# A change to a kernel

A Trainium2 kernel in Tile. Each change is traced through the code before it is run; then its result is given, and at the end why.

## The inputs

From the reference program:

~~~python
D_MODEL = 1024
BATCH = 1
SEQ = 1024
DEPTH = 1
N_META = 16
BLOCK = 128
WINDOW = 128
HEAD_DIM = 64
A_HEADS = D_MODEL // 256
A_V_DIM = 2 * HEAD_DIM
A_WIDTH = A_HEADS * A_V_DIM
B_HEADS = D_MODEL // 128
B_KV_HEADS = max(1, B_HEADS // 4)
B_GROUP = B_HEADS // B_KV_HEADS
B_WIDTH = B_HEADS * HEAD_DIM
D_FF = -(-8 * D_MODEL // (3 * 256)) * 256
EPS = 1e-6
QA_W = A_HEADS * 2 * HEAD_DIM
KA_W = A_HEADS * 2 * HEAD_DIM
VA_W = A_WIDTH
QB_W = B_WIDTH
KB_W = B_KV_HEADS * HEAD_DIM
VB_W = B_KV_HEADS * HEAD_DIM
GATE_W = D_MODEL
PROJ_W = QA_W + KA_W + VA_W + QB_W + KB_W + VB_W + 2 * GATE_W
kernel_name = "hybrid_diffattn_swa_gated_encoder"
_drawn_inputs = setup_inputs
def setup_inputs(seed: int = 0) -> dict:
    key = jax.random.key(seed)
    ks = jax.random.split(key, 20)
    def w(k, shape, fan_in):
        return jax.random.normal(k, shape, jnp.float32) * (fan_in ** -0.5)
    def gain(k, shape):
        return 1.0 + 0.02 * jax.random.normal(k, shape, jnp.float32)
    return {
        "x": jax.random.normal(ks[0], (BATCH, SEQ, D_MODEL), jnp.float32),
        "meta_tokens": jax.random.normal(ks[1], (N_META, D_MODEL), jnp.float32),
        "norm_mix": gain(ks[2], (DEPTH, D_MODEL)),
        "w_in": w(ks[3], (DEPTH, D_MODEL, PROJ_W), D_MODEL),
        "lambda_q1": 0.1 * jax.random.normal(ks[4], (DEPTH, HEAD_DIM), jnp.float32),
        "lambda_k1": 0.1 * jax.random.normal(ks[5], (DEPTH, HEAD_DIM), jnp.float32),
        "lambda_q2": 0.1 * jax.random.normal(ks[6], (DEPTH, HEAD_DIM), jnp.float32),
        "lambda_k2": 0.1 * jax.random.normal(ks[7], (DEPTH, HEAD_DIM), jnp.float32),
        "subln_gain": gain(ks[8], (DEPTH, A_V_DIM)),
        "sink_logits": 0.5 * jax.random.normal(ks[9], (DEPTH, B_HEADS), jnp.float32),
        "w_branch_a": w(ks[10], (DEPTH, A_WIDTH, D_MODEL), A_WIDTH),
        "w_branch_b": w(ks[11], (DEPTH, B_WIDTH, D_MODEL), B_WIDTH),
        "w_out": w(ks[12], (DEPTH, D_MODEL, D_MODEL), D_MODEL),
        "norm_ffn": gain(ks[13], (DEPTH, D_MODEL)),
        "w_ff_gate": w(ks[14], (DEPTH, D_MODEL, D_FF), D_MODEL),
        "w_ff_up": w(ks[15], (DEPTH, D_MODEL, D_FF), D_MODEL),
        "w_ff_down": w(ks[16], (DEPTH, D_FF, D_MODEL), D_FF),
        "norm_final": gain(ks[17], (D_MODEL,)),
    }
def setup_inputs(seed=0):
    import zlib
    import numpy as np
    out = dict(_drawn_inputs(seed))
    spreads = {}
    factors = {'norm_mix': 3.231,
     'lambda_k1': 3.904,
     'lambda_q2': 4.143,
     'subln_gain': 6.242,
     'sink_logits': 64.0,
     'norm_ffn': 3.974,
     'norm_final': 8.264}
    for name, (base, spread) in spreads.items():
        noise = np.random.default_rng([zlib.crc32(name.encode()), seed]).standard_normal(out[name].shape)
        drawn = base * np.exp(spread * noise) if base else spread * noise
        out[name] = __import__('jax').numpy.asarray(drawn.astype(out[name].dtype))
    for name, factor in factors.items():
        out[name] = (out[name] * factor).astype(out[name].dtype)
    return out
~~~

## The kernel

This version passes the check below. Parts that the changes do not touch are left out, as marked.

~~~python
from contextlib import ExitStack
from itertools import chain
import concourse.bass as bass
import concourse.tile as tile
from concourse import mybir
from concourse.masks import make_identity
from concourse._compat import with_exitstack
F32 = mybir.dt.float32
F32R = mybir.dt.float32r
BF16 = mybir.dt.bfloat16
I32 = mybir.dt.int32
AF = mybir.ActivationFunctionType
ALU = mybir.AluOpType
AX = mybir.AxisListType
PSUM = bass.MemoryType.PSUM
DRAM = bass.MemoryType.DRAM
P = 128
S = 1024
D = 1024
NM = 16
L = S + NM
DC = D // P
NT = S // P
HD = 64
AH = 4
BH = 8
BG = 2
FF = 2816
NF = FF // P
EPS = 1e-6
LAMBDA_INIT = 0.2
FAR = 1e32
SC = 5
N_WAIT = 3
PP2 = 2
COMBINE_POOL = (0, 1, 2, 3)
SLOTS = "sgsgsngsgsstntnt"
S_BUFS = (2, 2)
AT_BUFS = 2
G_BUFS = 2
GK_BUFS = 3
GR_BUFS = 5
GO_BUFS = 4
HOLD = 30
GT_BUFS = 4
WB_BUFS = 5
G_HEAD = 10
G_FIRST = 4
G_LAST = 4
QK_BUFS = 3
W_BUFS = 2
X_BUFS = 2
T_LAG = 1
V_AT = 2
E_STEPS = 1
OP_BUFS = 8
RING_RAW = 5
PAD = 96
P_BUFS = 7
S_TMP = 2
C_BUFS = 8
STAGGER = 3
NJ = NF // 2
SCHED = dict(schedule_with_timeline_sim=True)
C_QA, C_KA, C_VA, C_QB, C_KB, C_VB, C_GA, C_GB = 0, 512, 1024, 1536, 2048, 2176, 2304, 3328
@with_exitstack
def encoder_block(ctx: ExitStack, tc: tile.TileContext, x, meta, norm_mix, w_in, lq1, lk1, lq2, lk2,
# ... lines 68 to 73 left out
    def f32(ap):
        return ap.bitcast(F32)
    def pool(name, side="left", space=None, bufs=1):
        kw = {} if space is None else {"space": space}
        if space is not DRAM:
            kw["reuse_waits"] = "tile"
        cm = tc.tile_pool(name=name, bufs=bufs, side=side, **kw)
        p = cm.__enter__()
        return p, lambda: cm.__exit__(None, None, None)
# ... lines 83 to 85 left out
    def bank(p, tag, name, bufs):
        return p.tile([P, 512], F32, tag=tag, name=name, bufs=bufs)
    qa_d = [dram.tile([2, P, S], F32, name=f"qa_d{h}") for h in range(AH)]
    ka_d = [dram.tile([2, P, L], F32, name=f"ka_d{h}") for h in range(AH)]
    va_d = [dram.tile([P, 2, 9, P], F32, name=f"va_d{h}") for h in range(AH)]
    g_d = [dram.tile([P, S], F32, name=f"g_d{i}") for i in range(16)]
    ts_d = {p: dram.tile([P, 2, 4, 512], F32, name=f"ts_d{p}") for p in (5, 6, 7, 4)}
    ws_d = [dram.tile([P, 4, 4, P], F32, name=f"ws_d{k}") for k in range(8)]
    ya_d = [dram.tile([P, S], F32, name=f"ya_d{h}") for h in range(4)]
    yb_d = [dram.tile([2 * P, S], F32, name=f"yb_d{g}") for g in range(BG)]
    ident = const.tile([P, P], F32, name="ident")
    make_identity(nc, ident)
    ones = const.tile([P, 1], F32, name="ones")
    nc.gpsimd.memset(ones, 1.0)
    neg_half = const.tile([P, 4], F32, name="neg_half")
    nc.gpsimd.memset(neg_half, -0.5)
    def split(hi, lo, src, lo_eng):
        nc.scalar.activation(hi, src, AF.Copy)
        lo_eng.tensor_tensor(lo, src, f32(hi), ALU.subtract)
    def rstd_of(ss, n, parts, name):
        r = small.tile([P, 1], F32, tag="rstd", name=name)
        nc.gpsimd.tensor_scalar(r[:parts], ss, 1.0 / n, EPS, ALU.mult, ALU.add)
        nc.gpsimd.tensor_tensor(r[:parts], r[:parts], neg_half[:parts, 0:1], ALU.pow)
        return r
    def row(p, src, n, name):
        t = p.tile([P, n], F32, name=name, bufs=1)
        nc.sync.dma_start(t, src.broadcast_to([P, n]))
        return t
    def normed(p, src, parts, gain, name, tag="xn", bufs=2, on_pool=False):
        xn = p.tile([P, D], F32, tag=tag, name=f"xn_{name}", bufs=bufs)
        ss = small.tile([P, 1], F32, tag="ss", name=f"ss_{name}")
        nc.scalar.activation(xn[:parts], src, AF.Square, accum_out=ss[:parts])
        r = rstd_of(ss[:parts], D, parts, f"rstd_{name}")
        if on_pool:
            nc.gpsimd.tensor_scalar(xn[:parts], src, r[:parts], 1.0, ALU.mult, ALU.mult)
            nc.gpsimd.tensor_tensor(xn[:parts], xn[:parts], gain[:parts], ALU.mult)
        else:
            nc.vector.scalar_tensor_tensor(xn[:parts], src, r[:parts], gain[:parts], ALU.mult, ALU.mult)
        return xn
    def transposed(pp, xn, parts, hi, lo, at, name):
        for b in range(2):
            pt = pp(f"ptn_{name}_{b}").rearrange("p (c t) -> p c t", c=4)
            for c in range(4):
                k = 4 * b + c
                nc.tensor.transpose(pt[:, c, :parts], xn[:parts, k * P:(k + 1) * P], ident[:parts, :parts])
            h = hi[:, 4 * b:4 * b + 4, at:at + parts]
            nc.scalar.activation(h, pt[:, :, :parts], AF.Copy)
            nc.vector.tensor_tensor(lo[:, 4 * b:4 * b + 4, at:at + parts], pt[:, :, :parts], f32(h), ALU.subtract)
# ... lines 134 to 139 left out
    def pp_bank(name):
        return bank(psum1, "pp", name, 3 if psum1 is not psum2 else PP2)
    hT_hi = hpool.tile([P, DC, L], F32R, name="hT_hi")
    hT_lo = hpool.tile([P, DC, L], F32R, name="hT_lo")
    Q_CHUNKS = [(0, 512), (512, 512)]
    A_CHUNKS = [(0, 392), (392, 392), (784, 256)]
    KB_CHUNKS = [(0, 256), (256, 256), (512, 256), (768, 272)]
    QB_CHUNKS = [(0, 256), (256, 256), (512, 256), (768, 256)]
    K_CHUNKS = [(0, 384), (384, 384), (768, 272)]
    queue = []
    def prep(col, name, p=None, lo_eng=None):
        w = wpool.tile([P, DC, P], F32, tag="w", name=f"w_{name}", bufs=2)
# ... lines 152 to 156 left out
        if p:
            both = p.tile([P, 2, DC, P], F32R, tag="k0", name=f"wb_{name}", bufs=1)
            wh, wl = both[:, 0], both[:, 1]
        else:
            wh = wpool.tile([P, DC, P], F32R, tag="wh", name=f"wh_{name}", bufs=W_BUFS)
            wl = wpool.tile([P, DC, P], F32R, tag="wl", name=f"wl_{name}", bufs=W_BUFS)
# ... lines 163 to 173 left out
    def ensure(n):
        while order and len(prepped) < n:
            col = order.pop(0)
            prepped[col] = prep(col, f"c{col[0] if isinstance(col, tuple) else col}", lo_eng=nc.vector if col in on_vector else None)
    turning_v = []
    def project_steps(col, chunks, name, evac):
        wh, wl = prepped.pop(col)
        terms = [(wh, hT_hi), (wh, hT_lo), (wl, hT_hi)]
        for at, n in chunks:
            ps = pp_bank(f"pp_{name}_{at}")
            for c in range(DC):
                for i, (a, b) in enumerate(terms):
                    nc.tensor.matmul(ps[:, :n], a[:, c, :], b[:, c, at:at + n],
                                     start=(c == 0 and i == 0), stop=(c == DC - 1 and i == 2))
                if c == DC - 1:
                    evac(ps[:, :n], at, n)
                yield
    def project(col, chunks, name, evac):
        ensure(1)
        for i, _ in enumerate(project_steps(col, chunks, name, evac)):
            if i % DC == V_AT and turning_v:
                next(turning_v[0], None)
        ensure(W_BUFS - 1)
    def evac_split(scale, consume):
        def run(ps, at, n):
            st = stage.tile([P, 2, 512], F32R, tag="qk", name="qk_stage", bufs=QK_BUFS)
            hi, lo = st[:, 0, :n], st[:, 1, :n]
            if scale is None:
                nc.scalar.activation(hi, ps, AF.Copy)
                nc.vector.tensor_tensor(lo, ps, f32(hi), ALU.subtract)
            else:
                nc.scalar.activation(hi, ps, AF.Copy, scale=scale)
                nc.vector.scalar_tensor_tensor(lo, ps, scale, f32(hi), ALU.mult, ALU.subtract)
            consume(f32(st), at, n)
        return run
    def project_v(col, name, evac):
        vt = vtpool.tile([P, L + NM], F32, tag="vt", name=f"vt_{name}", bufs=1)
        project(col, K_CHUNKS, name, lambda ps, at, n: nc.scalar.copy(vt[:, at:at + n], ps))
        nc.vector.tensor_copy(vt[:, L:L + NM], vt[:, S:L])
        def turn():
            for b in range(3):
                nb = 4 if b < 2 else 1
                kp = P if b < 2 else 2 * NM
                pt = pp_bank(f"pv_{name}_{b}").rearrange("p (c t) -> p c t", c=4)
                for i in range(nb):
                    k = 4 * b + i
                    nc.tensor.transpose(pt[:kp, i, :], vt[:, k * P:k * P + kp], ident)
                evac(pt[:kp, :nb, :], 4 * b, nb, kp)
                yield
        turning_v[:] = [turn()]
    def flush_v():
        for g in turning_v:
            for _ in g:
                pass
    lowpool, close_low = pool("lowpool")
    for tag, size in (("k1", 2304), ("k0", 2080)):
        lowpool.tile([P, size], F32, tag=tag, name=f"{tag}_first", bufs=1)
    vtpool, close_vt = pool("vtpool")
    bpool, close_bpool = pool("bpool")
    kb = [(bpool if g else lowpool).tile([P, 2, NT, 144], F32R, tag=("k1", "kb")[g], name=f"kb{g}", bufs=1) for g in range(BG)]
    vb = [(bpool if g else vtpool).tile([P, 9, P], F32R, tag=("q1", "vb")[g], name=f"vb{g}", bufs=1) for g in range(BG)]
    mds = [bpool.tile([P, 4, P], F32, name=f"bmd{i}") for i in range(2)]
# ... lines 236 to 238 left out
    def kb_consume(st, at, n):
        b0, nb = at // P, n // P
        for g in range(BG):
            rows = slice(64 * g, 64 * g + 64)
            for hl in range(2):
                for var, dst in ((0, slice(64 * hl, 64 * hl + 64)), (1, slice(64 - 64 * hl, 128 - 64 * hl))):
                    nc.sync.dma_start(f32(kb[g])[dst, var, b0:b0 + nb, 0:P],
                                      st[rows, hl, :nb * P].rearrange("p (b k) -> p b k", k=P))
                    if n % P:
                        nc.sync.dma_start(f32(kb[g])[dst, var, :, P:144],
                                          st[rows, hl, nb * P:n].unsqueeze(1).broadcast_to([64, NT, NM]))
    def vb_evac(pt, k0, nb, kp):
        for g in range(BG):
            src = pt[:, :, 64 * g:64 * g + 64]
            hi = vb[g][:kp, k0:k0 + nb, 0:64]
            lo = vb[g][:kp, k0:k0 + nb, 64:128]
            nc.scalar.activation(hi, src, AF.Copy)
            nc.vector.tensor_tensor(lo, src, f32(hi), ALU.subtract)
    def new_qb(g):
        return bpool.tile([P, 4, S], F32R, tag="qb", name=f"qb{g}", bufs=1)
    def qb_steps(g, qb, jj):
        j = 2 * g + jj
        def consume(st, at, n):
            for par in range(2):
                for hl in range(2):
                    nc.sync.dma_start(f32(qb)[64 * hl:64 * hl + 64, 2 * jj + par, at:at + n],
                                      st[64 * par:64 * par + 64, hl, :n])
        return project_steps(C_QB + j * P, QB_CHUNKS if j < 2 else Q_CHUNKS, f"qb{j}", evac_split(qbs[:, j:j + 1], consume))
    def project_qb(g, qb):
        for jj in range(2):
            ensure(1)
            for _ in qb_steps(g, qb, jj):
                pass
            ensure(W_BUFS - 1)
    def attend_b(g, t, qb):
# ... lines 274 to 276 left out
        W = nb * 144
        j0 = b0 - t + 1
        tb = tbx[:, j0:j0 + nb, :].rearrange("p j k -> p (j k)")
        st = bpool.tile([P, 4, 432], F32, tag="bs", name=f"bs_{nm}", bufs=2)
        mn = small.tile([P, 4], F32, tag="bmn", name=f"bmn_{nm}")
        dn = small.tile([P, 4], F32, tag="bdn", name=f"bdn_{nm}")
        es = small.tile([P, 4], F32, tag="bes", name=f"bes_{nm}")
# ... lines 284 to 304 left out
        def finish():
            py = bank(psum1, "by", f"bpy_{nm}", 1)
            blocks = [(k, P, (k - b0) * 144) for k in range(b0, b1)] + [(8, P, (t - b0) * 144 + P)]
            for k, kp, o in blocks:
# ... lines 309 to 311 left out
                tr = bpool.tile([P, 2, 4, P], F32R, tag="btr", name=f"btr_{nm}_{k}", bufs=4)
# ... lines 313 to 315 left out
                for hl in range(2 if k < 8 else 1):
                    nc.tensor.matmul(py, vb[g][:kp, k, :], tr[:kp, hl].rearrange("p r t -> p (r t)"),
                                     start=(k == b0 and hl == 0), stop=(k == 8))
            y1 = bpool.tile([64, 512], F32, tag="by1", name=f"by1_{nm}", bufs=2)
            nc.scalar.copy(y1, py[64:128])
# ... lines 321 to 325 left out
    qbs = acon.tile([P, 4], F32, name="qbs")
# ... lines 327 to 329 left out
    gmix = bpool.tile([P, D], F32, tag="bys", name="gmix", bufs=1)
    xts, xns, done, early = {}, {}, [], []
    def load_x(t):
        xts[t] = bpool.tile([P, D], F32, tag="btr", name=f"x_{t}", bufs=4)
        if t < NT:
            nc.sync.dma_start(xts[t], x[t * P:(t + 1) * P, :])
        else:
            nc.sync.dma_start(xts[t][:NM], meta)
    def norm_x(t):
        parts = P if t < NT else NM
        i = len(done)
        done.append(t)
        p, tag, bufs = (vtpool, "vt", 1) if i % 3 == 2 else (bpool, "bs", 2)
        xns[t] = normed(p, xts.pop(t)[:parts], parts, gmix, f"a{t}", tag=tag, bufs=bufs)
    def turn_x(t):
        parts = P if t < NT else NM
        transposed(lambda name: bank(psum1, ("bt", "bs")[t % 2], name, 2), xns.pop(t), parts, hT_hi, hT_lo, t * P, f"a{t}")
    def advance(n):
        while n > 0 and early:
            g, left = early[0]
            next(g)
            n -= 1
            if left == 1:
                early.pop(0)
            else:
                early[0] = (g, left - 1)
    zeros = bpool.tile([P, 512], BF16, tag="by1", name="zeros", bufs=2)
# ... lines 357 to 369 left out
    zeros = bpool.tile([P, 512], BF16, tag="by1", name="zeros", bufs=2)
    nc.vector.tensor_scalar(zeros, xn0[:, 0:512], 0.0, None, ALU.mult)
    for _ in range(7):
        nc.tensor.matmul(idle, zeros[:, 0:P], zeros, start=True, stop=True)
# ... lines 374 to 410 left out
    dist = acon.tile([P, 1920], F32, name="dist")
    tbx = acon.tile([P, 3, 144], F32, name="tbx")
    for i in range(2):
        cols = slice(960 * i, 960 * i + 960)
        it = bpool.tile([P, 960], I32, tag="btr", name=f"it{i}", bufs=4)
        nc.gpsimd.iota(it, [[-1, 960]], base=896 - 960 * i, channel_multiplier=1)
        nc.vector.tensor_copy(dist[:, cols], it)
        neg = bpool.tile([P, 960], F32, tag="btr", name=f"neg{i}", bufs=4)
        nc.vector.tensor_scalar(neg, dist[:, cols], -1.0, None, ALU.mult)
        nc.vector.tensor_tensor(dist[:, cols], dist[:, cols], neg, ALU.max)
    far = bpool.tile([P, 384], F32, tag="btr", name="far", bufs=4)
    win = dist[:, 768:1152]
    nc.vector.tensor_scalar(far, win, 128.5, FAR, ALU.is_gt, ALU.mult)
    nc.vector.tensor_tensor(tbx[:, :, 0:P], win.rearrange("p (j k) -> p j k", j=3),
                            far.rearrange("p (j k) -> p j k", j=3), ALU.max)
    for j in range(3):
        nc.gpsimd.memset(tbx[:, j, P:144], 0.0 if j == 1 else FAR)
    far_a = acon.tile([P, 1], F32, name="far_a")
    nc.gpsimd.memset(far_a, 3e38)
    gsub = acon.tile([P, 1], F32, name="gsub")
    nc.sync.dma_start(gsub, subln.rearrange("o p -> p o"), allow_slow_non_contiguous=True)
    nc.vector.tensor_scalar(gsub, gsub, 1.0 - LAMBDA_INIT, None, ALU.mult)
    sinkb = acon.tile([P, BH], F32, name="sinkb")
    nc.sync.dma_start(sinkb, sink.broadcast_to([P, BH]))
    nsink = acon.tile([P, BH], F32, name="nsink")
    nc.vector.tensor_scalar(nsink, sinkb, -1.0, None, ALU.mult)
    neglam = acon.tile([P, 1], F32, name="neglam")
    lam_in = bpool.tile([P, 4, HD], F32, tag="by1", name="lam_in", bufs=2)
    for i, v in enumerate((lq1, lk1, lq2, lk2)):
        nc.sync.dma_start(lam_in[:, i, :], v.broadcast_to([P, HD]))
    lam_p = bpool.tile([P, 2, HD], F32, tag="bys", name="lam_p", bufs=1)
    nc.vector.tensor_tensor(lam_p, lam_in[:, 0::2, :], lam_in[:, 1::2, :], ALU.mult)
    lam_s = acon.tile([P, 2], F32, name="lam_s")
    nc.vector.tensor_reduce(lam_s, lam_p, AX.X, ALU.add)
    nc.scalar.activation(lam_s, lam_s, AF.Exp)
    nc.vector.tensor_scalar(neglam, lam_s[:, 1:2], lam_s[:, 0:1], LAMBDA_INIT, ALU.subtract, ALU.subtract)
    first_b = [attend_b(0, t, qb) for t in range(2)]
    project_v(C_VB, "vb", vb_evac)
    flush_v()
    def quad(hl, kh, half):
        return (hT_hi, hT_lo)[hl][:, 4 * kh:4 * kh + 4, half * 512:half * 512 + 512]
    tpool, close_tpool = pool("tpool", "right")
    def token_sums(c):
        tt = nc.gpsimd.tensor_tensor
        def new(name):
            return tpool.tile([P, 512], F32, tag="ta", name=f"ta{name}_{c}", bufs=3)
        def part(hl, kh, half):
            return f32(quad(hl, kh, half)[:, c])
        def keep(p, src):
            to = tpool.tile([P, 2, 512], F32R, tag="to", name=f"to{p}_{c}", bufs=2)
            split(to[:, 0], to[:, 1], src, nc.vector)
            nc.sync.dma_start(ts_d[p][:, :, c, :], f32(to))
        t1, low = new(1), new("l1")
        tt(t1, part(0, 0, 1), part(0, 0, 0), ALU.subtract)
        tt(low, part(1, 0, 1), part(1, 0, 0), ALU.subtract)
        tt(t1, t1, low, ALU.add)
        keep(5, t1)
        t3, t2 = new(3), new(2)
        tt(t3, part(0, 1, 1), part(0, 0, 1), ALU.subtract)
        tt(t2, part(1, 1, 1), part(1, 0, 1), ALU.subtract)
        tt(t3, t3, t2, ALU.add)
        keep(7, t3)
        tt(t2, t3, part(0, 0, 0), ALU.add)
        tt(t2, t2, part(1, 0, 0), ALU.add)
        keep(6, t2)
        t4 = new(4)
        tt(t4, part(0, 1, 0), t2, ALU.subtract)
        tt(t4, t4, part(1, 1, 0), ALU.add)
        keep(4, t4)
    def project_a(h):
        def q_consume(st, at, n):
            for m in range(2):
                nc.sync.dma_start(qa_d[h][m, :, at:at + n].rearrange("(a d) t -> d a t", a=2),
                                  st[64 * m:64 * m + 64, :, :n])
        def k_consume(st, at, n):
            for m in range(2):
                nc.sync.dma_start(ka_d[h][m, :, at:at + n].rearrange("(a d) t -> d a t", a=2),
                                  st[64 * m:64 * m + 64, :, :n])
        def va_evac(pt, k0, nb, kp):
            vs = stage.tile([P, 2, 4, P], F32R, tag="qk", name="va_stage", bufs=QK_BUFS)
            hi, lo = vs[:kp, 0, :nb, :], vs[:kp, 1, :nb, :]
            nc.scalar.activation(hi, pt, AF.Copy)
            nc.vector.tensor_tensor(lo, pt, f32(hi), ALU.subtract)
            nc.sync.dma_start(va_d[h][:kp, :, k0:k0 + nb, :], f32(vs)[:kp, :, :nb, :])
# ... lines 495 to 497 left out
    def units_b(g, qb, pending=(), extra=lambda t: None):
        pending = list(pending)
        for t in range(len(pending), NT):
            if len(pending) > 1:
                pending.pop(0)()
            pending.append(attend_b(g, t, qb))
            extra(t)
            if len(pending) > 1:
                pending.pop(0)()
        for p in pending:
            p()
    def load_sums(p, kh, half):
        for hl in range(2):
            nc.sync.dma_start(f32(quad(hl, kh, half)), ts_d[p][:, hl])
    G_ACT = {2: (1, 0), 5: (0, 1), 3: (1, 1), 1: (0, 0), 6: (1, 0), 7: (0, 1), 4: (1, 1)}
    G_OUT = {2: (0, 0), 5: (1, 1), 3: (0, 1), 1: (0, 0), 6: (0, 1), 7: (1, 1), 4: (1, 0)}
# ... lines 514 to 519 left out
    def g_weights(k, kh, c0, cn):
        at = (C_GB, C_GA)[k // 4] + k % 4 * 256 + c0
        return w_in[kh * 512:kh * 512 + 512, at:at + cn].rearrange("(c p) n -> p c n", p=P)
    raw_s = {}
    def load_s(n):
        k, c = n // 2, n % 2 * 2
        raw = raw_s[n] = tpool.tile([P, 2, 2, 256], F32, tag="to", name=f"gw_{k}_{c}", bufs=2)
        for kh in range(2):
            nc.sync.dma_start(raw[:, kh], g_weights(k, kh, 0, 256)[:, c:c + 2])
    def weight_sums(n):
        k, c = n // 2, n % 2 * 2
        raw, tt = raw_s.pop(n), nc.gpsimd.tensor_tensor
        a11, a21, a12, a22 = (raw[:, i, :, j * P:j * P + P] for i in range(2) for j in range(2))
        out = [tpool.tile([P, 2, 2, P], F32, tag="ta", name=f"gs{j}_{k}_{c}", bufs=3) for j in range(2)]
        s1, s2, s3, s4 = (x[:, i] for x in out for i in range(2))
        tt(s1, a21, a22, ALU.add)
        tt(s2, s1, a11, ALU.subtract)
        tt(s3, a11, a21, ALU.subtract)
        tt(s4, a12, s2, ALU.subtract)
        for j in range(2):
            nc.sync.dma_start(ws_d[k][:, 2 * j:2 * j + 2, c:c + 2], out[j])
    def g_place(p, k):
        row, half = G_OUT[p]
        return g_d[2 * k + row][:, half * 512:half * 512 + 512]
    def g_load(n, raw=None):
        p, k = order_g[n]
        if raw is None:
            raw = gpool.tile([P, 512], F32, tag="gr", name=f"gr{p}_{k}", bufs=GR_BUFS)
        raw = raw.rearrange("p (c n) -> p c n", n=P)
        nc.sync.dma_start(raw, ws_d[k][:, (5, 6, 7, 3).index(p)] if p in (5, 6, 7, 3) else
                          g_weights(k, *{2: (1, 0), 1: (0, 0), 4: (1, P)}[p], P))
        g_raw[p, k] = raw
    def g_split(n, op=None):
        p, k = order_g[n]
        if op is None:
            op = gpool.tile([P, 2, 4, P], F32R, tag="gop", name=f"gop{p}_{k}", bufs=GO_BUFS)
        split(op[:, 0], op[:, 1], g_raw.pop((p, k)), nc.gpsimd)
        g_ready[p, k] = op
        if p in (1, 6, 7):
            kept = g_kept[p, k] = gpool.tile([P, 512], F32, tag="gk", name=f"gk{p}_{k}", bufs=GK_BUFS)
            nc.sync.dma_start(kept, g_place(p, k))
    g_done = [0, 0]
    def g_ahead(n):
        for i, (what, far) in enumerate(((g_load, GR_BUFS - 1), (g_split, GO_BUFS - 1))):
            while g_done[i] < min(n + far, len(order_g)):
                what(g_done[i])
                g_done[i] += 1
    units_b(0, qb, first_b)
    for c in range(2):
        token_sums(c)
    project_a(0)
# ... lines 571 to 573 left out
    def load_k(h, m, k):
        nc.sync.dma_start(f32(k)[:, 0, :], ka_d[h][m])
        for hl in range(2):
            nc.sync.dma_start(f32(k)[64 - 64 * hl:128 - 64 * hl, 1, :], ka_d[h][m, 64 * hl:64 * hl + 64, :])
    def load_a1(h):
        q = [None, vtpool.tile([P, S], F32R, tag="q1", name=f"aq{h}_1", bufs=1)]
        k = [lowpool.tile([P, 2, L], F32R, tag=f"k{m}", name=f"ak{h}_{m}", bufs=1) for m in range(2)]
        nc.sync.dma_start(f32(q[1]), qa_d[h][1])
        load_k(h, 1, k[1])
        return q, k
    def load_a0(h, q, k):
        q[0] = apool.tile([P, S], F32R, tag="q0", name=f"aq{h}_0")
        nc.sync.dma_start(f32(q[0]), qa_d[h][0])
        if h:
            load_k(h, 0, k[0])
            return q, k, load_v(h)
        return q, k
    def load_v(h):
        v = apool.tile([P, 2, 9, P], F32R, tag="v", name=f"av{h}")
        nc.gpsimd.memset(f32(v)[:, 0, 8, :], 0.0)
        nc.sync.dma_start(f32(v)[:, :, 0:8, :], va_d[h][:, :, 0:8, :])
        nc.sync.dma_start(f32(v)[:2 * NM, 0, 8, :], va_d[h][:2 * NM, 0, 8, :])
        nc.sync.dma_start(f32(v)[2 * NM:3 * NM, 0, 8, :], va_d[h][:NM, 1, 8, :])
        return v
    order_pool = tc.manual_schedule(engines={mybir.EngineType.Pool})
    order_pool.__enter__()
    qb = new_qb(1)
    project_qb(1, qb)
# ... lines 602 to 605 left out
    def sums_of(t):
        for n in (2 * t, 2 * t + 1):
            weight_sums(n)
            if n < 14:
                load_s(n + 2)
# ... lines 611 to 613 left out
    s0s = [apool.tile([P, 9 * P], F32, name=f"as0_{i}") for i in range(2)]
    last_k0 = A_CHUNKS[-1][0]
    dist_m = apool.tile([P, NT, L - last_k0], F32, name="dist_m")
# ... lines 617 to 627 left out
    for k in range(0, 6, 2):
        ensure(1)
        wh, wl = prepped.pop((k, k + 1))
        for i in range(2):
            ps = pp_bank(f"pg2_{k + i}")
            for c in range(4):
                for j, (a, b) in enumerate(((wh, 0), (wh, 1), (wl, 0))):
                    nc.tensor.matmul(ps, a[:, 4 * i + c], quad(b, 1, 0)[:, c], start=(c == 0 and j == 0), stop=(c == 3 and j == 2))
            st = f32(stage.tile([P, 2, 512], F32R, tag="qk", name="gate_first", bufs=QK_BUFS))[:, 0]
            nc.scalar.copy(st, ps)
            nc.sync.dma_start(g_place(2, k + i), st)
        ensure(W_BUFS - 1)
    for n in range(2):
        g_load(n, tpool.tile([P, 512], F32, tag="ta", name=f"w_g{n}", bufs=3))
        g_split(n, tpool.tile([P, 2, 4, P], F32R, tag="to", name=f"w_gop{n}", bufs=2))
    g_load(2, tpool.tile([P, 512], F32, tag="ta", name="w_g2", bufs=3))
    g_done[:] = [3, 2]
    order_pool.__exit__(None, None, None)
    def gate_steps():
        for n, (p, k) in enumerate(order_g):
            g_ahead(n + 1)
            op, act = g_ready.pop((p, k)), G_ACT[p]
            if p in (2, 5, 1):
                g_bank[k] = pp_bank(f"pg{p}_{k}")
            ps = g_bank[k]
            for c in range(4):
                for i, (a, b) in enumerate(((0, 0), (0, 1), (1, 0))):
                    nc.tensor.matmul(ps, op[:, a, c], quad(b, *act)[:, c], start=(p in (2, 5, 1) and c == 0 and i == 0),
                                     stop=(p in (2, 3, 4) and c == 3 and i == 2), skip_group_check=True)
                if c == 3:
                    if p in (1, 6, 7):
                        st = g_kept.pop((p, k))
                        nc.vector.tensor_tensor(st, ps, st, ALU.add)
                    else:
                        st = gpool.tile([P, 512], F32, tag="g", name="gate_stage", bufs=G_BUFS)
# ... lines 663 to 672 left out
    close_wpool()
    gpool, close_gpool = pool("gpool", "right")
    g_ahead(0)
    ld = *ld, load_v(0)
    psum2, close_psum2 = pool("psum2", space=PSUM)
    psum1 = psum2
    apool2, close_apool2 = pool("apool2")
    apool3, close_apool3 = pool("apool3")
    def load_w(raw, o, src):
        nc.sync.dma_start(raw.rearrange("p (c n) -> p c n", n=P), src[:, o * P:(o + 1) * P].rearrange("(c p) n -> p c n", p=P))
    def branch_w(p, o, src, nme, raw=None):
        if raw is None:
            raw = raw_tile(f"wbr{nme}_{o}")[:, 0:512]
            load_w(raw, o, src)
        w = raw.rearrange("p (c n) -> p c n", n=P)
        wh = p.tile([P, 2, 4, P], F32R, tag="wh", name=f"wbh{nme}_{o}", bufs=WB_BUFS)
        split(wh[:, 0], wh[:, 1], w, nc.vector if nme == "a" and o >= 4 else nc.gpsimd)
        return wh
    def branch_mm(ps, w, src, tk):
        for j in range(4):
            for n, (a, b) in enumerate(((0, 0), (0, 1), (1, 0))):
                nc.tensor.matmul(ps, w[:, a, j, :], src(j, b, tk),
                                 start=(j == 0 and n == 0), stop=(j == 3 and n == 2))
    def scores_a(h, t, ld, s):
        slope = 2.0 ** -(2 * (h + 1))
        qs, ks, _ = ld
        nm = f"{h}_{t}"
        mn = small.tile([P, 2, 4], F32, tag="amn", name=f"amn_{nm}")
        dn = small.tile([P, 2], F32, tag="adn", name=f"adn_{nm}")
        u0 = 896 - t * P
        for m in (1, 0):
            s[m] = s0s[t % 2] if m == 0 else apool2.tile([P, L], F32, tag="s1", name=f"as1_{nm}", bufs=S_BUFS[1])
            low = far_a
            for i, (k0, n) in enumerate(A_CHUNKS):
                ps = bank(psum2, "sc", f"aps_{nm}_{m}_{k0}", SC)
                for vv in range(2):
                    nc.tensor.matmul(ps[:, :n], qs[m][:, t * P:(t + 1) * P], ks[m][:, vv, k0:k0 + n],
                                     start=(vv == 0), stop=(vv == 1))
                far_by = dist_m[:, t] if k0 == last_k0 else dist[:, u0 + k0:u0 + k0 + n]
                nc.vector.tensor_tensor_reduce(s[m][:, k0:k0 + n], ps[:, :n], far_by, slope, low,
                                               ALU.add, ALU.min, mn[:, m, i:i + 1])
                low = mn[:, m, i:i + 1]
                if i < 2:
                    yield
            nc.scalar.activation(s[m][:, 0:L], s[m][:, 0:L], AF.Exp, bias=low, scale=-1.0, accum_out=dn[:, m:m + 1])
            nc.vector.reciprocal(dn[:, m:m + 1], dn[:, m:m + 1])
            if m:
                (nc.gpsimd if t % 4 in COMBINE_POOL else nc.vector).tensor_scalar(
                    s[1][:, 0:L], s[1][:, 0:L], dn[:, 1:2], neglam, ALU.mult, ALU.mult)
            yield
        nc.vector.scalar_tensor_tensor(s[0][:, 0:L], s[0][:, 0:L], dn[:, 0:1], s[1][:, 0:L], ALU.mult, ALU.add)
        nc.vector.tensor_copy(s[0][:, L:L + 2 * NM].rearrange("p (a k) -> p a k", a=2),
                              s[0][:, S:L].unsqueeze(1).broadcast_to([P, 2, NM]))
# ... lines 726 to 739 left out
    def values_a(h, t, v, at_, py):
        cols = slice(t % 4 // 2 * 256, t % 4 // 2 * 256 + 256)
        for part in range(3):
            for k in range(3 * part, 3 * part + 3):
                kp = P
                for j, (a, b) in enumerate(((0, 0), (0, 1), (1, 0)) if k < 8 else ((0, 0),)):
                    nc.tensor.matmul(py[:, cols], v[:kp, a, k, :], at_[:kp, k, b, :],
                                     start=(k == 0 and j == 0), stop=(k == 8))
            yield
    def normed_a(h, c, py):
        nm = f"{h}_{c}"
        ysq = apool2.tile([P, 512], F32, tag="ysq", name=f"ysq_{nm}", bufs=1)
        nc.scalar.activation(ysq, py, AF.Square)
        yg = apool2.tile([P, 512], F32, tag="yg", name=f"yg_{nm}", bufs=2)
        nc.scalar.activation(yg, py, AF.Copy, scale=gsub)
# ... lines 755 to 758 left out
        f = small.tile([P, 4], F32, tag="af", name=f"af_{nm}", bufs=2)
        nc.vector.tensor_scalar(f, pst[:, 0:4], 1.0 / P, EPS, ALU.mult, ALU.add)
        nc.gpsimd.tensor_tensor(f, f, neg_half, ALU.pow)
        for _ in range(N_WAIT):
            yield
        pf = bank(psum2, "sc", f"apf_{nm}", SC)
        for i in range(4):
            nc.tensor.transpose(pf[:, i * P:(i + 1) * P], f[:, i:i + 1].broadcast_to([P, P]), ident)
        nc.vector.tensor_tensor(yg, yg, pf, ALU.mult)
        nc.sync.dma_start(ya_d[h][:, c * 512:c * 512 + 512], yg)
        yield
    n_gates = [4 * len(order_g) - HOLD]
    def fill(n):
        while n > 0 and n_gates[0] > 0:
            n, n_gates[0] = n - 1, n_gates[0] - 1
            next(gates, None)
    acc = [None]
    def turn(done):
        h, t, s, at_, v = done
        yield from transpose_a(h, t, s[0], at_)
    def later(done):
        h, t, s, at_, v = done
        if t % 4 == 1:
            acc[0] = bank(psum2, "acc", f"apy_{h}_{t}", 1)
        yield from values_a(h, t, v, at_, acc[0])
        if t % 4 == 3:
            yield from normed_a(h, t // 4, acc[0])
    order_pe = tc.manual_schedule(engines={mybir.EngineType.PE})
    order_pe.__enter__()
    tiles, turning, tail = [], iter(()), []
    def step_tail():
        while tail and next(tail[0], True):
            tail.pop(0)
    for n in range(AH * NT + T_LAG):
        scoring, turning = iter(()), iter(())
        if n < AH * NT:
            h, t = divmod(n, NT)
            if t == 0:
# ... lines 797 to 799 left out
            if t % 2 == 0:
                at_ = apool3.tile([P, 9, 2, 256], F32R, tag="at", name=f"at{h}_{t}", bufs=AT_BUFS)
            s = [None, None]
            tiles.append((h, t, s, at_, ld[2]))
            scoring = scores_a(h, t, ld, s)
            if n == AH * NT - 1:
                yb_raw = [lowpool.tile([P, 2, S], F32, tag=f"k{m}", name=f"yb_raw{m}", bufs=1) for m in (1, 0)]
        else:
            fill(G_LAST)
        if n >= T_LAG:
            turning = turn(tiles[n - T_LAG])
        for what in SLOTS:
            if what == "s":
                next(scoring, None)
            elif what == "t":
                next(turning, None)
            elif what == "n":
                step_tail()
            else:
                fill(1)
        for _ in scoring:
            pass
        if n == AH * NT - 1:
            for g in range(BG):
                nc.sync.dma_start(yb_raw[g], yb_d[g].rearrange("(j p) s -> p j s", p=P))
        for _ in turning:
            pass
        if n >= T_LAG and tiles[n - T_LAG][1] % 2:
            tail.append(later(tiles[n - T_LAG]))
    n_gates[0] += HOLD
    raw_w = []
    while tail:
        step_tail()
        fill(3)
        if g_done[0] == len(order_g) and not raw_w:
            raw_w += [gpool.tile([P, 512], F32, tag="gr", name=f"raw_w{o}", bufs=GR_BUFS) for o in range(2)]
            for o in range(2):
                load_w(raw_w[o], o, w_bb)
    order_pe.__exit__(None, None, None)
    close_apool3()
    close_apool2()
# ... lines 841 to 844 left out
    tb = [ypool.tile([P, 4, S], F32, name="tb"), *yb_raw]
    first_w = [branch_w(ypool, o, w_bb, "b", raw_w[o]) for o in range(2)]
    def tb_row(o, tk):
        return tb[0][:, o, tk] if o < 4 else tb[o // 2 - 1][:, o % 2, tk]
# ... lines 849 to 853 left out
    def ps_bank(name):
        return bank(psum3, "bank", name, 8)
    pad, close_pad = pool("pad", "right")
    pad.tile([P, PAD // 4], F32, name="pad")
    ring, close_ring = pool("ring", "right")
    def op_tile(name):
        return ring.tile([P, 2, 512], F32R, tag="op", name=name, bufs=OP_BUFS)
    def raw_tile(name):
        return ring.tile([P, 1024], F32, tag="raw", name=name, bufs=RING_RAW)
    wos = {}
    def prep_wo(q, c):
        w = raw_tile(f"wo_{q}_{c}")[:, 0:512]
        nc.sync.dma_start(w, w_o[c * P:(c + 1) * P, q * 512:q * 512 + 512])
        wos[q, c] = op_tile(f"woh_{q}_{c}")
        split(wos[q, c][:, 0], wos[q, c][:, 1], w, nc.gpsimd)
    ya0pool, close_ya0 = pool("ya0pool")
    ybpool, close_yb = pool("ybpool")
    yb_t = [ybpool.tile([P, 2, S], F32R, name=f"yb{j}") for j in range(4)]
# ... lines 872 to 875 left out
    def yb(j, b, tk):
        return yb_t[j][:, b, tk]
    ya_t, raw_ya = {}, {}
    def load_ya(half):
        for i in range(2):
            raw_ya[half, i] = raw_tile(f"raw_ya{half}_{i}")
            for k in range(2):
                nc.sync.dma_start(raw_ya[half, i][:, k * 512:k * 512 + 512], ya_d[2 * i + k][:, half * 512:half * 512 + 512])
    def split_ya(half, j, p):
        ya_t[half, j] = p.tile([P, 2, 512], F32R, name=f"ya{half}_{j}")
        split(ya_t[half, j][:, 0], ya_t[half, j][:, 1], raw_ya[half, j // 2][:, j % 2 * 512:j % 2 * 512 + 512], nc.vector)
    def ya(j, b, tk):
        return ya_t[tk.start // 512, j][:, b]
    def gated(i, o, half, w, src):
        tk = slice(half * 512, half * 512 + 512)
        gt = ypool.tile([P, 512], F32, tag="gt", name=f"gt_{i}_{o}_{half}", bufs=GT_BUFS)
        nc.sync.dma_start(gt, g_d[8 * i + o][:, tk])
        nc.scalar.activation(gt, gt, AF.Sigmoid)
        ps = ps_bank(f"ppa_{o}_{half}_{i}")
        branch_mm(ps, w, src, tk)
        return gt, ps, tk
    order_pe = tc.manual_schedule(engines={mybir.EngineType.PE})
    order_pe.__enter__()
    for o in range(DC):
        w = first_w[o] if o < 2 else branch_w(ypool, o, w_bb, "b")
        for half in range(2):
            gt, ps, tk = gated(0, o, half, w, yb)
            nc.vector.tensor_tensor(tb_row(o, tk), gt, ps, ALU.mult)
        if o in (1, 5):
            load_ya(o // 4)
# ... lines 906 to 912 left out
    mT = mpool.tile([P, DC, 2, S], F32R, name="mT")
    gffn = row(mpool, norm_ffn, D, "gffn")
    first_f = [mpool.tile([P, 1024], F32, name=f"first_f{i}") for i in range(2)]
    ws_a = {}
    order_a = [(o, h) for b in range(0, DC, 4) for h in range(2) for o in range(b, b + 4)]
    for n, (o, half) in enumerate(order_a):
        if o not in ws_a:
            ws_a[o] = branch_w(ypool, o, w_ba, "a")
        gt, ps, tk = gated(1, o, half, ws_a[o], ya)
        nc.vector.tensor_tensor(gt, gt, ps, ALU.mult)
        nc.gpsimd.tensor_tensor(gt, gt, tb_row(o, tk), ALU.add)
        split(mT[:, o, 0, tk], mT[:, o, 1, tk], gt, nc.vector)
# ... lines 925 to 932 left out
    def half_op(p, name):
        return p.tile([P, 2, 4, 512], F32R, name=name)
    def h2_tile(name):
        return h2pool.tile([P, D], F32, tag="h2", name=name, bufs=NT)
    b11, b21, b22 = (half_op(bops, n) for n in ("b11", "b21", "b22"))
    h2 = []
    for t in range(NT):
        h2.append(h2_tile(f"h2_{t}"))
        nc.sync.dma_start(h2[t], x[t * P:(t + 1) * P, :])
    h2_d = [dram.tile([P, D], F32, name=f"h2_d{t}") for t in range(NT)]
    def out_mm(ps, t, q, c):
        for n, (a, b) in enumerate(((0, 0), (0, 1), (1, 0))):
            nc.tensor.matmul(ps, mT[:, c, a, t * P:(t + 1) * P], wos[q, c][:, b],
                             start=(c == 0 and n == 0), stop=(c == DC - 1 and n == 2))
    def out_add(ps, t, q):
        cols = slice(q * 512, q * 512 + 512)
        nc.vector.tensor_tensor(h2[t][:, cols], h2[t][:, cols], ps, ALU.add)
    first, rest, order_pm = (1, 2), (6, 5, 7, 3, 4), (1, 2, 6, 5, 7, 3, 4)
    N_EARLY = 3
# ... lines 952 to 957 left out
    a_d = {p: [dram.tile([P, 512], F32, name=f"aop_{p}_{j}") for j in range(NJ)] for p in order_pm}
    ops, prepared, used, loaded, freed = {}, [0], [0], [0], [0]
    def prepare(limit=OP_BUFS):
        while prepared[0] < len(steps):
            kind, s = steps[prepared[0]]
            need = 1 if kind == "f" else 2
            if used[0] + need > limit or (kind == "d" and prepared[0] >= nf + loaded[0]):
                break
            used[0] += need
            ops[kind, s] = weights(s[2], s[0], s[1]) if kind == "f" else ops_pm(*s)
            prepared[0] += 1
        while prepared[0] >= nf and loaded[0] < min(len(steps) - nf, freed[0] + RING_RAW):
            load_d(*steps[nf + loaded[0]][1])
            loaded[0] += 1
    raws, temps, spools = {}, {}, []
    def load_unit(i, fp, ahead=None):
        src = (w_g, w_u)[i]
        if ahead is not None:
            w = ahead.rearrange("p (c n) -> p c n", n=P)
            nc.sync.dma_start(w, src[:, fp * 256:fp * 256 + P].rearrange("(c p) n -> p c n", p=P))
            raws[i, fp, 0], raws[i, fp, 1] = w[:, 0:4], w[:, 4:8]
            return
        for kh in range(2):
            w = raw_tile(f"wf{i}_{fp}_{kh}").rearrange("p (c n) -> p c n", n=256)
            nc.sync.dma_start(w, src[kh * 512:kh * 512 + 512, fp * 256:fp * 256 + 256].rearrange("(c p) n -> p c n", p=P))
            raws[i, fp, kh] = w
    def weights(i, fp, p):
        if (p == 1 and fp) or (p == 6 and fp < N_EARLY):
            load_unit(i, fp, raw_tile(f"wf{i}_{fp}") if p == 1 and fp < N_EARLY else None)
        nm = f"{i}_{fp}_{p}"
        tt = nc.vector.tensor_tensor
        a11, a12 = (raws[i, fp, kh][:, :, 0:P] for kh in range(2))
        a21, a22 = (raws[i, fp, kh][:, :, P:256] for kh in range(2)) if p not in first else (None, None)
        src = {1: a11, 2: a12, 6: a11, 7: a21, 3: a12, 4: a22}.get(p)
        if p == 6:
            s1 = temps[i, fp] = spools[0].tile([P, 4, P], F32, tag="s", name=f"s1_{nm}", bufs=S_TMP)
# ... lines 994 to 1004 left out
    def load_d(p, j):
        ra = raws_d[p, j] = raw_tile(f"ra_{p}_{j}")
        def block(row, col, out):
            r = (2 * j + row) * P
            nc.sync.dma_start(out, w_d[r:r + P, col * 512:col * 512 + 512])
        nc.sync.dma_start(ra[:, 0:512], a_d[p][j])
        if p == 1:
# ... lines 1012 to 1014 left out
            else:
                missing.append(lambda: block(0, 1, wt["c"][:, j]))
        elif p == 2:
            block(1, 0, wt["d"][:, j])
            block(1, 1, wt["b"][:, j])
    missing = []
    def ops_pm(p, j):
        nm = f"{p}_{j}"
        tt = nc.vector.tensor_tensor
        ra = raws_d.pop((p, j))
        left, tmp = ra[:, 0:512], ra[:, 512:]
        def later(*steps):
            late.extend(steps)
# ... lines 1028 to 1046 left out
        else:
            late.append(lambda: freed.__setitem__(0, freed[0] + 1))
        return oa, ob
    def four(t):
        return t.rearrange("p (c t) -> p c t", c=4)
    xns, sums_t, held = {}, {}, {}
    def norm_f(t):
        xn = raw_tile(f"xn_f{t}")
        ss = small.tile([P, 1], F32, tag="ss", name=f"ss_f{t}")
        nc.scalar.activation(xn, h2[t], AF.Square, accum_out=ss)
        r = rstd_of(ss, D, P, f"rstd_f{t}")
        nc.vector.scalar_tensor_tensor(xn, h2[t], r, gffn, ALU.mult, ALU.mult)
        nc.sync.dma_start(h2_d[t], h2[t])
        xns[t] = xn
    def turn_f(t):
        xn = xns.pop(t)
        half, u = divmod(t, 4)
        cols = slice(u * P, u * P + P)
        pts = []
        kept = None if half else h2_tile(f"kept_{u}")
        for b in range(2):
            pt = four(ps_bank(f"ptn_f{t}_{b}"))
            for c in range(4):
                k = 4 * b + c
                nc.tensor.transpose(pt[:, c, :], xn[:, k * P:(k + 1) * P], ident)
            pts.append(pt)
            if b or not half:
                op = b22 if half else (b11, b21)[b]
                nc.scalar.activation(op[:, 0, :, cols], pt, AF.Copy)
                nc.vector.tensor_tensor(op[:, 1, :, cols], pt, f32(op[:, 0, :, cols]), ALU.subtract)
            if not half:
                nc.scalar.copy(four(kept[:, b * 512:b * 512 + 512]), pt)
        if not half:
# ... lines 1080 to 1117 left out
    def p_tile(name):
        return pcopy.tile([P, 512], F32, tag="pc", name=name, bufs=P_BUFS)
    def c_tile(name):
        return cpools[0].tile([P, 512], F32, tag="c", name=name, bufs=C_BUFS) if cpools else p_tile(name)
    def split_t(u):
        cols = slice(u * P, u * P + P)
        for p in (6, 5, 7, 4):
            split(t_ops[p][:, 0, :, cols], t_ops[p][:, 1, :, cols], sums_t[u][p], nc.gpsimd if p == 4 else nc.vector)
# ... lines 1126 to 1139 left out
        def result(key, src, other=None):
            if i == 0:
                c = g[key] = c_tile(f"c_{nm}_{key}")
                if other is not None:
                    nc.vector.tensor_tensor(c, src, other, ALU.add)
                    src = c
                nc.scalar.activation(c, src, AF.Silu)
            else:
                if other is not None:
                    nc.vector.tensor_tensor(other, src, other, ALU.add)
                    src = other
                nc.vector.tensor_tensor(g[key], g[key], src, ALU.mult)
# ... lines 1152 to 1179 left out
    AFTER = {0: 5, 2: 6, 4: 7}
# ... lines 1181 to 1201 left out
    y = ypool.tile([P, NT, D], F32, name="y")
    wtpool, close_wt = pool("wtpool")
    wt.update({n: wtpool.tile([P, NJ, 512], F32, name=f"wd_{n}") for n in "abcde"})
    upool, close_u = pool("upool")
    nfin = upool.tile([P, D], F32, name="nfin")
# ... lines 1207 to 1211 left out
    BANKS = {1: 1, 6: 1, 7: 1, 4: 1, 2: 2, 5: 5, 3: 5}
    TARGET = {1: (0, 0), 2: (0, 0), 6: (0, 1), 3: (0, 1), 5: (1, 1), 7: (1, 1), 4: (1, 0)}
    LOADS = {2: (0, 0, 0), 6: (4, 0, 1), 5: (4, 1, 1), 3: (4, 1, 0)}
    def product_d(p, j, us_):
        oa, ob = ops["d", (p, j)]
        if BANKS[p] not in sets:
            sets[BANKS[p]] = [ps_bank(f"pd_{p}_{u}") for u in range(4)]
        ps = sets[BANKS[p]]
        for u in us_:
            for k, (a, b) in enumerate(((0, 0), (0, 1), (1, 0))):
                nc.tensor.matmul(ps[u], oa[:, a, u * P:(u + 1) * P], ob[:, b, :],
                                 start=(p in (1, 2, 5) and j == 0 and k == 0),
                                 stop=(p in (2, 3, 4) and j == NJ - 1 and k == 2), skip_group_check=True)
    def evict(p, u):
# ... lines 1226 to 1229 left out
        if p in (2, 3, 7, 4):
            if t not in sums:
                sums[t] = upool.tile([P, 2], F32, name=f"ss_o{t}")
            sq = upool.tile([P, 512], F32, tag="sq", name=f"sq_{t}_{col}", bufs=2)
# ... lines 1234 to 1244 left out
        o = upool.tile([P, D], F32, tag="o", name=f"o_{t}", bufs=2)
        r = small.tile([P, 1], F32, tag="rstd", name=f"rstd_o{t}")
# ... lines 1247 to 1255 left out
    def finish_last(t):
        ss = sums[t]
        r = small.tile([P, 1], F32, tag="rstd", name=f"rstd_o{t}")
        nc.gpsimd.tensor_scalar(r, ss[:, 0:1], ss[:, 1:2], 1.0 / D, ALU.add, ALU.mult)
        nc.gpsimd.tensor_tensor(r, r, neg_half[:, 0:1], ALU.pow)
        yield
        o = upool.tile([P, D], F32, tag="o", name=f"o_{t}", bufs=2)
        nc.vector.scalar_tensor_tensor(o[:, 0:512], y[:, t, 0:512], r, nfin[:, 0:512], ALU.mult, ALU.mult)
        nc.sync.dma_start(out[t * P:(t + 1) * P, 0:512], o[:, 0:512])
        nc.scalar.activation(o[:, 512:], y[:, t, 512:], AF.Copy, scale=r)
        nc.sync.dma_start(out[t * P:(t + 1) * P, 512:], o[:, 512:])
    def advance_all():
        for g in list(running):
            if next(g, True):
                running.remove(g)
# ... lines 1271 to 1310 left out
_INS = ['x', 'meta_tokens', 'norm_mix', 'w_in', 'lambda_q1', 'lambda_k1', 'lambda_q2', 'lambda_k2',
        'subln_gain', 'sink_logits', 'w_branch_a', 'w_branch_b', 'w_out', 'norm_ffn', 'w_ff_gate',
        'w_ff_up', 'w_ff_down', 'norm_final']
_OUTS = [((1, 1024, 1024), 'float32')]
def kernel(**inputs):
# ... lines 1316 to 1322 left out
    for name in _INS:
        a = _np.ascontiguousarray(inputs[name])
        arrays[f"in_{name}_dram"] = a
        args.append(nc.dram_tensor(f"in_{name}_dram", a.shape, _mybir.dt.from_np(a.dtype), kind="ExternalInput").ap())
    for i, (shape, dtype) in enumerate(_OUTS):
        dt = _mybir.dt.from_np(_np.dtype(dtype))
        args.append(nc.dram_tensor(f"out_{i}_dram", shape, dt, kind="ExternalOutput").ap())
# ... lines 1330 to 1335 left out
~~~

## The check

Each version is built for the chip and then run in the instruction-level simulator with its race detector on. The run must end, and the outputs must be finite and agree with the reference within bounds. A version can fail by a data race, a semaphore race, a deadlock, NaN or inf, wrong values, a read of memory that it has not written, or a refusal by the build. The simulator fills memory that was never written with NaN and refuses most reads of bytes that still belong to an earlier tile. Tile gives a tile its slot at its first write; tiles of one tag take their slots in the order in which the code first writes them, while other ready work may be reordered; a deadlock over slots is found when the kernel is built. The race detector takes semaphore waits and drains, with what follows from them, as order. Queue order serves between TensorE's matmuls and transposes, except in the row-tile case below; on another engine it does not order a compute instruction's write after an earlier compute instruction's read, whatever the distance. It also counts as data races, when nothing orders them, two engines on one PSUM bank and 32-partition quadrant, reads included; two matmuls from different row tiles of one tiling mode into one bank and quadrant; and two Pool instructions in which different Q7 cores both read or both write the same 16 partitions, the cores being counted from each operand's start partition. A wait on an engine's compute instruction covers its earlier compute instructions. Most reads of SBUF or PSUM bytes last written under another tensor's name are refused, padding included.

## Change 1, to the kernel above

~~~diff
--- before.py
+++ after.py
@@ -559,11 +559,19 @@
             kept = g_kept[p, k] = gpool.tile([P, 512], F32, tag="gk", name=f"gk{p}_{k}", bufs=GK_BUFS)
             nc.sync.dma_start(kept, g_place(p, k))
     g_done = [0, 0]
+    held_back = None
     def g_ahead(n):
         for i, (what, far) in enumerate(((g_load, GR_BUFS - 1), (g_split, GO_BUFS - 1))):
             while g_done[i] < min(n + far, len(order_g)):
-                what(g_done[i])
+                if i and held_back is not None:
+                    held_back.append(g_done[i])
+                else:
+                    what(g_done[i])
                 g_done[i] += 1
+    def let_go(n):
+        while n > 0 and held_back:
+            g_split(held_back.pop(0))
+            n -= 1
     units_b(0, qb, first_b)
     for c in range(2):
         token_sums(c)
@@ -673,6 +681,7 @@
     close_wpool()
     gpool, close_gpool = pool("gpool", "right")
     g_ahead(0)
+    held_back = []
     ld = *ld, load_v(0)
     psum2, close_psum2 = pool("psum2", space=PSUM)
     psum1 = psum2
@@ -693,6 +702,7 @@
             for n, (a, b) in enumerate(((0, 0), (0, 1), (1, 0))):
                 nc.tensor.matmul(ps, w[:, a, j, :], src(j, b, tk),
                                  start=(j == 0 and n == 0), stop=(j == 3 and n == 2))
+    behind_first, n_tile = [], [0]
     def scores_a(h, t, ld, s):
         slope = 2.0 ** -(2 * (h + 1))
         qs, ks, _ = ld
@@ -712,13 +722,22 @@
                 nc.vector.tensor_tensor_reduce(s[m][:, k0:k0 + n], ps[:, :n], far_by, slope, low,
                                                ALU.add, ALU.min, mn[:, m, i:i + 1])
                 low = mn[:, m, i:i + 1]
+                if i == 1 and behind_first:
+                    behind_first.pop(0)()
                 if i < 2:
                     yield
             nc.scalar.activation(s[m][:, 0:L], s[m][:, 0:L], AF.Exp, bias=low, scale=-1.0, accum_out=dn[:, m:m + 1])
-            nc.vector.reciprocal(dn[:, m:m + 1], dn[:, m:m + 1])
-            if m:
-                (nc.gpsimd if t % 4 in COMBINE_POOL else nc.vector).tensor_scalar(
-                    s[1][:, 0:L], s[1][:, 0:L], dn[:, 1:2], neglam, ALU.mult, ALU.mult)
+            def scaled(m=m):
+                nc.vector.reciprocal(dn[:, m:m + 1], dn[:, m:m + 1])
+                if m:
+                    (nc.gpsimd if t % 4 in COMBINE_POOL else nc.vector).tensor_scalar(
+                        s[1][:, 0:L], s[1][:, 0:L], dn[:, 1:2], neglam, ALU.mult, ALU.mult)
+            if m and n_tile[0] == 0:
+                behind_first.append(scaled)
+            else:
+                scaled()
+            if n_tile[0] == 0:
+                let_go(1)
             yield
         nc.vector.scalar_tensor_tensor(s[0][:, 0:L], s[0][:, 0:L], dn[:, 0:1], s[1][:, 0:L], ALU.mult, ALU.add)
         nc.vector.tensor_copy(s[0][:, L:L + 2 * NM].rearrange("p (a k) -> p a k", a=2),
@@ -790,6 +809,10 @@
         while tail and next(tail[0], True):
             tail.pop(0)
     for n in range(AH * NT + T_LAG):
+        n_tile[0] = n
+        if n == 0:
+            order_first = tc.manual_schedule(engines={mybir.EngineType.Activation, mybir.EngineType.DVE})
+            order_first.__enter__()
         scoring, turning = iter(()), iter(())
         if n < AH * NT:
             h, t = divmod(n, NT)
@@ -819,6 +842,10 @@
                 fill(1)
         for _ in scoring:
             pass
+        if n == 0:
+            let_go(9)
+            held_back = None
+            order_first.__exit__(None, None, None)
         if n == AH * NT - 1:
             for g in range(BG):
                 nc.sync.dma_start(yb_raw[g], yb_d[g].rearrange("(j p) s -> p j s", p=P))
~~~

### Trace

1. Hunks in order.
- `g_ahead`: new `held_back`; for `i == 1` a split index is queued instead of traced; `let_go(n)` traces queued `g_split`s. Touches tags `gop` (4 slots), `gk` (3), `gr` (5), dict `g_ready`.
- After `g_ahead(0)`: `held_back = []`.
- New `behind_first`, `n_tile`.
- `scores_a`: reciprocal of `dn[:, 1:2]` and the Pool scale of `s[1]` are deferred for tile 0; `let_go(1)` after each `m`.
- Loop head: manual order on Activation and DVE at `n == 0`, nested inside `order_pe`.
- After scoring at `n == 0`: `let_go(9)`, `held_back = None`, manual order closed.

2. Name scope. `held_back` is assigned only in the body of `encoder_block`; `g_ahead` and `let_go` read it as a closure and mutate the list in place. It is `None` until after `g_ahead(0)`, a list during tile 0, then `None`, where `let_go` is no longer called since `n_tile[0] != 0`. No binding error arises.

3. Counters at entry. `g_done[:] = [3, 2]`, then `g_ahead(0)` runs with `held_back` still `None`: loads up to `min(0+4)` give load 3; splits up to `0+3` give split 2. So `g_done = [4, 3]`, and `g_ready` holds steps 0, 1, 2. The ops of steps 0 and 1 sit in `tpool` tag `to`; step 2 has `gop` slot 0.

4. Which gate steps run in tile 0? `gate_steps` lines 663 to 672 (the yield and the creation of `gates`) and lines 797 to 799 (any head fill with `G_HEAD` or `G_FIRST`) are left out. `n_gates = 4 * len(order_g) - HOLD` gives four yields per step, one per `c`. `SLOTS = "sgsgsngsgsstntnt"` has four `g`. From the printed lines, tile 0 advances the generator four times, which is one gate step, or the end of one and the start of the next.

5. Can `g_ready.pop((p, k))` miss a held split? Step j calls `g_ahead(j+1)`: splits below j+4 are queued, then it pops op j. Step 0 queues 3; step 1 queues 4; step 2 queues 5. The first held op is 3, popped only at advance 13. Slot walk for tile 0:
- s1: m=1, i=0, yield. g1.
- s2: m=1, i=1, `behind_first` empty, yield. g2.
- s3: m=1, i=2, Exp, `scaled` deferred, `let_go(1)`. n. g3.
- s4: m=0, i=0. g4.
- s5: m=0, i=1, deferred `scaled` runs.
- s6: m=0, i=2, Exp, `scaled()`, `let_go(1)`.
Starting at step 0 on the printed fills alone, g1 queues 3 and s3 traces split 3; the second `let_go` and `let_go(9)` then find an empty list. A miss needs advance 13 before s3, that is 11 or more unprinted advances while the list is active. On the printed fills it is far off, and a head fill of `G_HEAD = 10` would put advances 11 and 12 before s3 and advance 13 at g3, just after split 3 is traced.

6. Order of `gr` slots with splits held. Load j takes `gr` for j ≥ 3: loads 3 to 7 fill five slots, load 8 needs split 3 to have read raw 3. Load 8 is traced by `g_ahead(5)`, step 4, advance 17. Tile 0 does not get there on four printed advances, nor on fourteen. `g_split` pops `g_raw[p, k]`, always loaded earlier, since loads lead splits by one.

7. `gop` and `gk` slots. Splits are still traced in rising order. `gop`: ops 2, 3, 4, 5 fill four slots; op 6 needs the matmuls of step 2 done. Split 6 is reached at step 3 start, after step 2's matmuls were traced, so it is traced no earlier than that. Each split moves only later than before, never past its consumer (step 5), so every release it needs precedes it in trace order. A `kept` load from `g_place(p, k)` could only move later, thus still after the store it reads; it is popped in step j at `c == 3`, after the split.

8. Deferred `scaled`. `m=m` binds 1. It runs in s5, after the Exp with `accum_out=dn[:, 1:2]` traced in s3, and before `scalar_tensor_tensor(s[0], s[0], dn[:, 0:1], s[1], ...)`, traced in `for _ in scoring`, since the six `s` slots end on the sixth yield. Between s3 and s5 the m=0 work writes `s[0]`, `mn[:, 0, :]` and `sc` banks only, and does not read `dn` or `s[1]`. `behind_first` gets one entry and loses it at m=0, i=1; for later tiles it stays empty and `scaled()` runs in place. `low` is not used by `scaled`. `dn` is first written by the m=1 Exp as before. Values and operands are unchanged; `t % 4 = 0` still selects Pool with SBUF operands.

9. Deadlock under fixed PE, ACT and DVE order? Within the block all three follow trace order, and every data dependency points back in trace order. Slot waits remain:
- `sc`: six tiles on `SC = 5`; the sixth waits for the DVE reduce of the first, the earliest DVE instruction of the tile.
- `pp` with `PP2 = 2`: PE was already in trace order; the evacuations on ACT or DVE are traced inside the gate step, before a later bank is first written.
- `s1`: first of two slots. `at_` is first written at n=1, outside the block.
- The ACT half of `split` waits for a sync DMA of raw j and a `gop` slot, both released by earlier-traced work (steps 6, 7). The Pool half follows the ACT half and is not pinned.
- `amn`, `adn`: first use, slots free.
A forced order that equals trace order adds only backward edges, so no cycle forms among them.

10. Block nesting. `order_first` opens inside `order_pe` on a disjoint engine set and closes before it, last in first out. At n=0 `turning` is empty (`n >= T_LAG` false) and `tail` is empty, so no generator is left half run except `gates`, which only traces at `next`. The Trainium skill does not say how nested manual orders are treated; the printed lines show proper pairing.

11. Races. No semaphore or wait is removed; Tile derives the waits from the new trace order. The riskiest pair is Pool's in-place write of `s[1]` after DVE's reciprocal and before DVE's combine; both are ordinary tile dependencies on `dn` and `s[1]`. The reciprocal's write to `dn[:, 1:2]` and ACT's later write to `dn[:, 0:1]` are different bytes of SBUF. PSUM use per bank is unchanged. No tile is added, so space is the same.

12. Weighing. No fault follows from the printed lines. The remaining risks, in order: a `g_ready.pop` of a held op or a `gr` slot cycle if unprinted fills exceed the counts of steps 5 and 6, then refusal of the nested manual order. The riskiest new access is the pop of op 3, closed by `let_go(1)` in s3; the deferred scale is closed by `behind_first.pop(0)()` at m=0, i=1. The version is expected to pass.

Verdict before the run: it passes the check (chance of passing: 84 in 100).

### Result

The version passed the check.

## Why change 1 passed

A near version read memory that it had not written, or went out of bounds:

~~~text
RuntimeError: Attempt to read data for sbuf tensor adn_0_0_3916 (id: 438) accessed memory that's uninitialized
~~~

From that version to this one:

~~~diff
--- before.py
+++ after.py
@@ -728,5 +728,5 @@
                     yield
             nc.scalar.activation(s[m][:, 0:L], s[m][:, 0:L], AF.Exp, bias=low, scale=-1.0, accum_out=dn[:, m:m + 1])
-            def scaled():
+            def scaled(m=m):
                 nc.vector.reciprocal(dn[:, m:m + 1], dn[:, m:m + 1])
                 if m:
~~~

The most fragile place is the closure `scaled`, which tile 0 puts into `behind_first` during the pass `m = 1` and calls later. `behind_first.pop(0)()` runs at `i == 1` of the next pass of `for m in (1, 0)`, when the loop variable is already 0. The rule comes from the code: a closure reads `m` at call time unless `def scaled(m=m)` binds it at definition.

With the binding, the deferred call takes the reciprocal of `dn[:, 1:2]`, which the `m = 1` Exp wrote through `accum_out`. It then scales `s[1]` before the final `scalar_tensor_tensor` reads it.

The near version has `def scaled():`. There the deferred call sees `m = 0` and traces `nc.vector.reciprocal(dn[:, 0:1], dn[:, 0:1])`. Apart from the reciprocals in place, that column is written only by the Exp after chunk `i == 2` of the `m = 0` pass, which is traced later. The message names `adn_0_0_3916`, which is `dn` for `h = 0`, `t = 0`, the only tile that defers. It does not name the instruction, but the two versions differ in this one line, and this reciprocal is the only read of `dn` that the line moves onto a column not yet written. In that version `if m:` is also false, so `s[1]` of tile 0 would miss its scaling (not run to the outputs). The kernel before the change had no closure; these lines ran in place.

On a chip. No chip run of this version is shown, and a pass in the simulator leaves that open.

The trace in hindsight. Step 8 decided it: "`m=m` binds 1", with the deferred call placed after the Exp that writes `dn[:, 1:2]` and before the combine. Steps 4 to 6 rested on left-out lines: the yield count of `gate_steps` was inferred from `4 * len(order_g)`, and the head fills were unprinted. Step 9 took the placement of the gate evacuations partly from left-out lines. Step 10 left the nested manual order open. The pass settles that no held op was popped early, that no `gr` or `gop` slot cycle forms at build, and that the nesting is accepted. Step 12 listed those, the `gop` slot cycle aside, as the remaining risks and did not name the late binding, the fault the near version shows.

To carry over. When a change wraps traced instructions in a closure and calls it in a later trip of the enclosing loop, check that each loop variable it indexes with is bound at definition. Then check that the slice it reads has its writer traced before the call.
